# A change to a kernel

A Trainium2 kernel in raw Bass. Each change is traced through the code before it is run; then its result is given, and at the end why.

## The inputs

From the reference program:

~~~python
D_MODEL = 1024
BATCH = 1
SEQ = 256
DEPTH = 2
DEC_BATCH = 8
DEC_SEQ = 4
PAST_LEN = 1024
PAGE_SIZE = 128
N_A_LAYERS = DEPTH // 2
N_B_LAYERS = DEPTH - N_A_LAYERS
N_DENSE = (DEPTH + 1) // 2
N_MOE = DEPTH // 2
A_HEADS = 8
A_DQK = D_MODEL // (2 * A_HEADS)
A_DV = D_MODEL // A_HEADS
A_CHUNK = 64
GATE_CAP = 15.0
A_PROJ = A_HEADS * (2 * A_DQK + 2 * A_DV + 2)
B_HEADS = 8
Q_LORA = 384
KV_LORA = 256
NOPE_DIM = 128
ROPE_DIM = 64
B_DV = 128
ROPE_THETA = 10000.0
Q_BLOCK = 128
SOFTMAX_SCALE = (NOPE_DIM + ROPE_DIM) ** -0.5
D_FF = 2752
N_EXPERTS = 8
TOP_K = 2
D_FF_EXPERT = 3584
EPS = 1e-6
kernel_name = "yoco_mlstm_mla_moe_step"
~~~

The reference program's inputs, by name, type and shape:

~~~text
x_prompt: float32 [1, 256, 1024]
x_sample: float32 [8, 4, 1024]
state_C: float32 [1, 8, 8, 64, 128]
state_n: float32 [1, 8, 8, 64]
state_m: float32 [1, 8, 8]
cache_ckv: float32 [80, 128, 256]
cache_krope: float32 [80, 128, 64]
page_table: int32 [8, 8]
g_norm_a: float32 [1, 1024]
w_in_a: float32 [1, 1024, 3088]
b_gate_a: float32 [1, 16]
g_head_a: float32 [1, 8, 128]
w_out_a: float32 [1, 1024, 1024]
g_kv: float32 [1024]
w_dkv: float32 [1024, 320]
g_ckv: float32 [256]
w_uk: float32 [256, 8, 128]
w_uv: float32 [256, 8, 128]
g_norm_b: float32 [1, 1024]
w_dq: float32 [1, 1024, 384]
g_q: float32 [1, 384]
w_uq: float32 [1, 384, 1536]
w_o_b: float32 [1, 1024, 1024]
g_ffn_d: float32 [1, 1024]
w_gate_d: float32 [1, 1024, 2752]
w_up_d: float32 [1, 1024, 2752]
w_down_d: float32 [1, 2752, 1024]
g_ffn_m: float32 [1, 1024]
w_router: float32 [1, 1024, 8]
w_gate_m: float32 [1, 8, 1024, 3584]
w_up_m: float32 [1, 8, 1024, 3584]
w_down_m: float32 [1, 8, 3584, 1024]
g_final: float32 [1024]
~~~

## The kernel

This version passes the check below. Parts that the changes do not touch are left out, as marked.

~~~python
from contextlib import ExitStack
import concourse.bass as bass
from concourse import mybir
# ... lines 4 to 9 stand in the diff
TP = 256
NB, NS = 8, 4
TS = NB * NS
T = TP + TS
TOK = [(0, P, 0), (P, P, 1), (TP, TS, 2)]
# ... lines 15 to 18 left out
NOPE, ROPE = 128, 64
CKV = 256
CT = CKV // P
# ... lines 22 to 29 left out
FLAST = FF - (FT - 1) * P
E = 8
FE = 3584
CW = 512
CE = FE // CW
# ... lines 35 to 40 stand in the diff
ITEMS = E + EXTRA
GAINS = [("g_norm_a", DC), ("g_head_a", H), ("g_ffn_d", DC), ("g_kv", DC), ("g_norm_b", DC), ("g_ffn_m", DC),
         ("g_ckv", CT), ("g_q", QT)]
G0, GROWS = {}, 0
for _name, _rows in GAINS:
# ... lines 46 to 49 left out
MCONSTS = [("tri", P), ("iota", P), ("eidx", 2 * E), ("kbase", 2 * E), ("valid", 3)]
C0, CCOLS = {}, 0
for _name, _cols in CONSTS:
    C0[_name] = (CCOLS, _cols)
    CCOLS += _cols
M0, MCOLS = {}, 0
# ... lines 56 to 61 stand in the diff
    ALU = mybir.AluOpType
    ACT = mybir.ActivationFunctionType
    AX = mybir.AxisListType
    with ExitStack() as ctx:
        ctx.enter_context(nc.allow_non_contiguous_dma(reason="state vectors and gate biases: a few KiB in all"))
        def sb(name, shape, dt=F32):
# ... lines 68 to 74 stand in the diff
        gT = sb("gT", [P, GROWS])
        wg = sb("wg", [P, DC, 2 * H])
        cols = sb("cols", [P, 16])
# ... lines 78 to 84 stand in the diff
        def c(name, rows=P):
            a, n = C0[name]
# ... lines 87 to 93 stand in the diff
            n = 1
            for d in dims:
                n *= d
            v = arena[0:rows, at:at + n]
            if len(dims) == 2:
                return v.rearrange("p (a b) -> p a b", a=dims[0])
            if len(dims) == 3:
                return v.rearrange("p (a b d) -> p a b d", a=dims[0], b=dims[1])
            return v
        ident, ones = c("ident"), c("ones")
        xtok = area(0, 3, D)
# ... lines 105 to 145 left out
        ukT = area(11040, H, CKV)
        ctk = [area(13248 + 2560 * k, NPG, CKV) for k in range(2)]
        crk = [area(13248 + 2560 * k + NPG * CKV, NPG, ROPE) for k in range(2)]
        acc_sq = area(0, DC, T)
        def stdv(k):
# ... lines 151 to 159 stand in the diff
        gfin = area(11296, D)
        sl = [area(12320, CW), area(12832, CW)]
        rt = area(13344, 1600)
        lg, mk, gt, pos = (rt[:, 24 * k:24 * (k + 1)].rearrange("p (a b) -> p a b", a=3) for k in range(4))
        oh1, oh2, top = (rt[:, 96 + 24 * k:120 + 24 * k].rearrange("p (a b) -> p a b", a=3) for k in range(3))
# ... lines 165 to 170 left out
        nf = rt[:, 352:360]
        p48 = rt[:, 360:408].rearrange("p (a b) -> p a b", a=3)
        idu = sb("idu", [P, 3, 8], U32)
        names = """ld_const ld_x ld_gain ld_tiny ld_wg ld_state ld_ac ld_pages ld_wr ld_gf
            gt_full gt_ready bg_ready x_full x_ready sq_ready ss_full std_ready xn_ready
            ga_full ga_free gd_full gd_free gates_full lf_ready rows_ready uT_full uT_ready e_ready
            qe_ready inter_full inter_tok inter_ready s_full D_made exp_done W_made nd_full em_done h_made kd_made
            st_full st_free hsq_ready hss_full hstd_ready y_ready stored
            ckv_raw ckv_ready kr_ready cq_raw cq_ready ss2_full std2_ready sq2_ready
# ... lines 180 to 190 stand in the diff
            return w[:, c0:c0 + n].rearrange("(c p) n -> p c n", p=P)
        def chunk(name, w, c0, n):
            k = w.shape[0] // P
            chunks.append((name, [(k, n, 0, P, rows_of(w, c0, n))]))
# ... lines 195 to 197 left out
        for n in range(2):
            chunk(f"o{n}", w_in, 2 * hq + hv + n * CW, CW)
        for n in range(2):
            chunk(f"v{n}", w_in, 2 * hq + n * CW, CW)
        for n in range(2):
            chunk(f"out{n}", w_out, n * CW, CW)
        FCH = [(n * CW, min(CW, FF - n * CW)) for n in range((FF + CW - 1) // CW)]
# ... lines 205 to 218 left out
        chunk("uv", i["w_uv"].rearrange("c h n -> c (h n)"), 0, hv)
        for n in range(2):
            chunk(f"wo{n}", i["w_o_b"][0], n * CW, CW)
        NPRE = len(chunks)
        CH = {name: n for n, (name, _) in enumerate(chunks)}
        arrive, slot_sum = [], [0] * SLOTS
        for n, (_, parts) in enumerate(chunks):
            slot_sum[n % SLOTS] += 16 * len(parts)
            arrive.append(slot_sum[n % SLOTS])
        release = {}
# ... lines 229 to 242 stand in the diff
            n_ga, n_gd = [0], [0]
            def arrived(name):
                pe.wait_ge(w_full[CH[name] % SLOTS], arrive[CH[name]])
            def out_a():
# ... lines 247 to 255 left out
            def done_a(ins, last_of=None):
                ins.then_inc(S["ga_full"], 1)
                if last_of:
                    release[CH[last_of]] = (S["ga_full"], n_ga[0])
            def done_d(ins, last_of=None):
                ins.then_inc(S["gd_full"], 1)
                if last_of:
                    release[CH[last_of]] = (S["gd_full"], n_gd[0])
            def product(o, pairs):
                for n, (w, x) in enumerate(pairs):
                    ins = pe.matmul(o, w, x, start=(n == 0), stop=(n == len(pairs) - 1))
                return ins
            def sum_squares(k, chunks_, sq, first):
                if k:
                    pe.wait_ge(S["std_ready"], k)
                for m in range(chunks_):
                    pe.wait_ge(S["sq_ready"], first + m + 1)
# ... lines 273 to 288 left out
            w = wview("k0", DC, CW)
# ... lines 290 to 298 left out
            product(bank[4][0:H, 0:T], [(wg[:, k, 0:H], xn[:, k, :]) for k in range(DC)])
            product(bank[5][0:H, 0:T], [(wg[:, k, H:2 * H], xn[:, k, :]) for k in range(DC)]).then_inc(S["gates_full"], 1)
            arrived("q0")
            w = wview("q0", DC, CW)
            for m in range(HP):
                o = out_a()
                ins = product(o[:, 0:T], [(w[:, k, m * P:(m + 1) * P], xn[:, k, :]) for k in range(DC)])
                done_a(ins, "q0" if m == HP - 1 else None)
            for m in range(DC):
                name = f"o{m // 4}"
                arrived(name)
                w = wview(name, DC, CW)
                o = out_a()
                ins = product(o[:, 0:T], [(w[:, k, (m % 4) * P:(m % 4 + 1) * P], xn[:, k, :]) for k in range(DC)])
                done_a(ins, name if m % 4 == 3 else None)
            for n in range(2):
                name = f"v{n}"
                arrived(name)
                w = wview(name, DC, CW)
                for t0, tn, tt in TOK:
                    o = out_d()
                    ins = product(o[0:tn, :], [(xn[:, k, t0:t0 + tn], w[:, k, :]) for k in range(DC)])
# ... lines 321 to 366 left out
            def attend(h):
                if h:
                    pe.wait_ge(S["h_made"], h)
                pe.matmul(bank[4][:, 0:T], ident[0:H, h:h + 1].to_broadcast([H, P]), rA, start=True,
                          stop=True).then_inc(S["m_full"], 1)
# ... lines 372 to 492 left out
            def up_q(h):
# ... lines 494 to 500 left out
                ins = product(o[0:ROPE, 0:T], [(w[:, k, a + NOPE:a + NOPE + ROPE], cq[:, k, :]) for k in range(QT)])
# ... lines 502 to 549 left out
            def cache_transposes(b):
                pe.wait_ge(ck_full[b % 2], 16 * 2 * NPG * (b // 2 + 1))
                for g in range(6):
# ... lines 553 to 555 left out
                    part, half = g // 2, g % 2
                    for pg in range(4):
                        page = half * 4 + pg
                        src = ctk[b % 2][:, page, part * P:(part + 1) * P] if part < CT else crk[b % 2][:, page, :]
                        rows = P if part < CT else ROPE
                        ins = pe.transpose(bank[n % 2][0:rows, pg * P:(pg + 1) * P], src, ident)
# ... lines 562 to 610 left out
            arrived("uv")
            w = wview("uv", CT, hv)
            for h in range(H):
                o = out_d()
                product(o[:, TP:T].rearrange("p (b s) -> p b s", s=NS),
                        [(w[:, k, h * DV:(h + 1) * DV], qls[:, k, :, h * NS:(h + 1) * NS]) for k in range(CT)])
                ins = product(o[:, 0:TP], [(w[:, k, h * DV:(h + 1) * DV], qlat[:, k, h, :]) for k in range(CT)])
                done_d(ins, "uv" if h == H - 1 else None)
            heads_out = n_gd[0]
            for m in range(DC):
                name = f"wo{m // 4}"
                arrived(name)
                w = wview(name, DC, CW)
# ... lines 624 to 632 left out
            for t0, tn, tt in TOK:
                ins = product(bank[4][0:tn, tt * E:(tt + 1) * E], [(xn[:, k, t0:t0 + tn], wg[:, k, 0:E]) for k in range(DC)])
            ins.then_inc(S["lg_full"], 1)
            for src in (xn, xT):
                for t0, tn, tt in TOK:
                    for half in range(2):
                        o = out_d()
                        for q in range(4):
                            ins = pe.transpose(o[0:tn, q * P:(q + 1) * P], src[:, half * 4 + q, t0:t0 + tn], ident)
# ... lines 642 to 644 left out
            pe.wait_ge(S["ld_gf"], 32)
            tri = mc("tri")
            for t0, tn, tt in TOK:
                ins = product(bank[4][:, 32 + tt * E:32 + (tt + 1) * E],
                              [(ones, mk[:, s, :]) for s in range(tt)] + [(tri, mk[:, tt, :])])
            ins = product(bank[4][:, 64:64 + E], [(ones, mk[:, s, :]) for s in range(3)])
            ins.then_inc(S["rank_full"], 1)
            def gather(half):
                for q in range(4):
                    m = half * 4 + q
                    for t0, tn, tt in TOK:
                        ins = pe.matmul(bank[6 + half][:, q * P:(q + 1) * P], xtk[0:tn, tt, m * P:(m + 1) * P],
                                        Pm[0:tn, tt, :], start=(tt == 0), stop=(tt == 2))
                ins.then_inc(S["misc_full"], 1)
            pe.wait_ge(S["p_made"], 1)
            gather(0)
            gather(1)
# ... lines 662 to 683 stand in the diff
                    for q in range(KD):
# ... lines 685 to 700 stand in the diff
                free(0)
                for t0, tn, tt in TOK:
                    ins = pe.transpose(bank[6][:, t0:t0 + tn], Pg[0:tn, tt, :], ident[0:tn, 0:tn])
                ins.then_inc(S["misc_full"], 1)
                for j in range(CE - 1):
                    gate(j + 1)
                    turn(j)
                    up(j + 1)
                    down(j)
                turn(CE - 1)
                pe.wait_ge(S["p_made"], it + 2)
                free(1 + CE)
                gather(0)
                down(CE - 1)
                free(2 + CE)
                gather(1)
                pe.wait_ge(S["y_free"], it + 2)
                for u, (t0, tn, tt) in enumerate(TOK):
                    for half in range(2):
                        n = 1 + CE + 2 + 2 * u + half
                        free(n)
                        pe.matmul(bank[6 + n % 2][0:tn, :], PTg[:, t0:t0 + tn], ysb[:, half * CW:(half + 1) * CW],
                                  start=True, stop=True).then_inc(S["misc_full"], 1)
        @block.vector
        def _(v):
            chain = [0]
            def link(ins):
                chain[0] += 1
                ins.then_inc(S["dchain"], 1)
                v.wait_ge(S["dchain"], chain[0])
# ... lines 731 to 737 left out
            def normalise(k, chunks_, src, gname, dst, ready, first=True, every=True):
                if first:
                    v.wait_ge(S["std_ready"], k + 1)
                    link(v.reciprocal(stdv(k), stdv(k)))
                for m in range(chunks_):
                    ins = v.scalar_tensor_tensor(out=dst[:, m, :], in0=src[:, m, :], scalar=gain(gname, m),
                                                 in1=stdv(k), op0=ALU.mult, op1=ALU.mult)
# ... lines 745 to 749 left out
            v.tensor_scalar(tiny[:, 2:4], tiny[:, 0:2], 1.0 / CAP, None, ALU.mult).then_inc(S["bg_ready"], 1)
# ... lines 751 to 763 left out
            link(v.tensor_scalar(rU, rU, CAP, None, ALU.mult))
            link(v.tensor_scalar(rE, rE, -1.0, None, ALU.mult))
# ... lines 766 to 771 left out
            link(v.tensor_tensor(rU, rU, rA, ALU.subtract))
# ... lines 773 to 776 left out
            link(v.tensor_scalar(rE[:, 0:TP], rU[:, 0:TP], rM[:, TP - 1:TP], None, ALU.subtract))
            for t in range(NS):
                link(v.tensor_tensor(step(rE, t), step(rU, t), step(rM, NS - 1), ALU.subtract))
            zt = rZ[:, 0:TS].rearrange("p (b s) -> p b s", s=NS)
            for t in range(NS):
                link(v.tensor_tensor(zt[:, :, t], m0, step(rM, t), ALU.subtract))
            link(v.tensor_tensor(rZ[:, TS:TS + NB], m0, step(rM, NS - 1), ALU.subtract))
# ... lines 784 to 786 left out
            link(v.tensor_scalar(rA, rA, -1.0, None, ALU.mult))
            v.tensor_scalar(rM, rM, -1.0, None, ALU.mult).then_inc(S["rows_ready"], 1)
# ... lines 789 to 799 left out
            v.tensor_tensor(qdiag, qT[:, :, TP:T].rearrange("p j (b s) -> p j b s", s=NS),
                            eI[:, :, :].rearrange("p j (b s) -> p j b s", s=NS), ALU.mult).then_inc(S["qe_ready"], 1)
            for t0, tn, tt in TOK:
                o = in_d()
                free_d(v.tensor_tensor(Ke[0:tn, tt, :].rearrange("p (h k) -> p h k", h=H),
                                       o[0:tn, :].rearrange("p (h k) -> p h k", h=H),
                                       uT[0:tn, tt, H:2 * H].unsqueeze(2).to_broadcast([tn, H, DK]), ALU.mult))
# ... lines 807 to 829 left out
            for h in range(H):
# ... lines 831 to 836 left out
                v.tensor_tensor(Wt[:, 0:TP + P], Dh[h % 2][:, 0:TP + P], s[:, 0:TP + P], ALU.mult)
                v.tensor_tensor(Wt[0:TS, TP + P:WM], Dh[h % 2][0:TS, TP + P:WM], s[0:TS, TP + P:WM],
                                ALU.mult).then_inc(S["W_made"], 1)
# ... lines 840 to 843 left out
                link(v.scalar_tensor_tensor(out=den, in0=den, scalar=-1.0, in1=den, op0=ALU.mult, op1=ALU.max))
                link(v.tensor_tensor(den, den, bank[4][:, 0:T], ALU.max))
                link(v.reciprocal(den, den))
                v.tensor_tensor(xn[:, h, 0:TP], bank[5][:, 0:TP], den[:, 0:TP], ALU.mult)
                link(v.tensor_tensor(inN[:, h, :], bank[5][:, TP:T], inN[:, h, :], ALU.add))
                v.tensor_tensor(xn[:, h, TP:T], inN[:, h, :], den[:, TP:T], ALU.mult).then_inc(S["h_made"], 1)
# ... lines 850 to 855 left out
            def mask_keys(b):
                v.tensor_scalar(kmb[b % 2], Ke[0:TS, 2, :], c("bsel", TS)[:, b:b + 1], None, ALU.mult).then_inc(S["kd_made"], 1)
# ... lines 858 to 873 left out
            for h in range(H):
                v.wait_ge(S["hstd_ready"], h + 1)
                link(v.reciprocal(den, bank[4 + h % 2][:, 0:T]))
                link(v.scalar_tensor_tensor(out=xn[:, h, :], in0=xn[:, h, :], scalar=gain("g_head_a", h), in1=den,
                                            op0=ALU.mult, op1=ALU.mult))
                v.tensor_tensor(oT[:, h, :], oT[:, h, :], xn[:, h, :], ALU.mult).then_inc(S["y_ready"], 1)
# ... lines 880 to 886 left out
            for f in range(FT):
# ... lines 888 to 890 left out
                free_d(v.tensor_tensor(hT[0:rows, f, :], sg[f % 2][0:rows, :], o[0:rows, 0:T], ALU.mult))
            residual()
            normalise(2, DC, xT, "g_kv", hn, "xn_ready")
            normalise(2, DC, xT, "g_norm_b", xn, "xn_ready", first=False)
# ... lines 895 to 899 left out
            def rotate(n, src):
                v.wait_ge(S["rot_full"], n)
                v.tensor_tensor(rt2, bank[4][0:ROPE, 0:T], c("sin", ROPE), ALU.mult)
                link(v.tensor_tensor(src, src, c("cos", ROPE), ALU.mult))
# ... lines 904 to 929 left out
            def softmax_max(n, s, rows, mask_at, mask):
                mx, nb = (cols[0:rows, 4 * k + n % 2:4 * k + n % 2 + 1] for k in range(2))
# ... lines 932 to 935 left out
                v.tensor_scalar(nb, mx, -SCALE, None, ALU.mult).then_inc(S["max_ready"], 1)
            def reciprocal_sum(n, rows):
                sm = cols[0:rows, 8 + n % 2:9 + n % 2]
# ... lines 939 to 947 left out
            for u, (h, q) in enumerate(units):
                keys = (q + 1) * P
                p = prob2[u % 2][:, 0:keys]
                v.tensor_scalar(p, p, reciprocal_sum(u, P), None, ALU.mult).then_inc(S["p_ready"], 1)
# ... lines 952 to 959 left out
            def cache_evac(b):
                for g in (1, 3, 5):
                    n = 6 * b + g
                    v.wait_ge(S["tp_full"], n + 1)
                    part, half = g // 2, g % 2
                    if part < CT:
                        ins = v.tensor_copy(cacheT[:, part, half * 512:(half + 1) * 512], bank[1][:, :])
                    else:
                        ins = v.tensor_copy(cacheR[:, half * 512:(half + 1) * 512], bank[1][0:ROPE, :])
# ... lines 969 to 974 left out
            for b in range(NB):
# ... lines 976 to 988 left out
                v.tensor_scalar(osb, bank[3][0:TS, 0:CKV], rs, None, ALU.mult).then_inc(S["os_ready"], 1)
# ... lines 990 to 995 left out
            for dst in (xtk, acc):
                for t0, tn, tt in TOK:
                    for half in range(2):
                        o = in_d()
                        free_d(v.tensor_copy(dst[0:tn, tt, half * CW:(half + 1) * CW], o[0:tn, :]))
            v.wait_ge(S["lg_full"], 1)
            v.wait_ge(S["ld_gf"], 32)
            link(v.memset(rt[:, 0:408], 0.0))
            link(v.tensor_copy(lg[:, 0:2, :], bank[4][:, 0:2 * E].rearrange("p (a b) -> p a b", a=2)))
            link(v.tensor_copy(lg[0:TS, 2, :], bank[4][0:TS, 2 * E:3 * E]))
# ... lines 1006 to 1009 left out
            iota8 = mc("iota")[:, 0:E].unsqueeze(1).to_broadcast([P, 3, E])
            link(v.tensor_tensor(oh1, iota8, idf[:, :, 0:1].to_broadcast([P, 3, E]), ALU.is_equal))
            link(v.tensor_tensor(oh2, iota8, idf[:, :, 1:2].to_broadcast([P, 3, E]), ALU.is_equal))
            link(v.tensor_tensor(mk, oh1, oh2, ALU.add))
            v.tensor_tensor(mk, mk, mc("valid").unsqueeze(2).to_broadcast([P, 3, E]), ALU.mult).then_inc(S["mask_ready"], 1)
            v.tensor_tensor(gk[:, :, 1:2], top[:, :, 1:2], top[:, :, 0:1], ALU.subtract).then_inc(S["mask_ready"], 1)
            v.wait_ge(S["gk_exp"], 1)
            link(v.tensor_scalar(gk[:, :, 0:1], gk[:, :, 1:2], 1.0, None, ALU.add))
            link(v.reciprocal(gk[:, :, 0:1], gk[:, :, 0:1]))
            link(v.tensor_tensor(gk[:, :, 1:2], gk[:, :, 1:2], gk[:, :, 0:1], ALU.mult))
            link(v.tensor_tensor(oh1, oh1, gk[:, :, 0:1].to_broadcast([P, 3, E]), ALU.mult))
            link(v.tensor_tensor(oh2, oh2, gk[:, :, 1:2].to_broadcast([P, 3, E]), ALU.mult))
# ... lines 1022 to 1025 left out
            link(v.tensor_tensor(pos, pos, mk, ALU.mult))
            link(v.tensor_scalar(pos, pos, -1.0, None, ALU.add))
            link(v.tensor_copy(posI[:, :, 0:E], pos))
            link(v.tensor_copy(gateI[:, :, 0:E], gt))
            def one_hots(item):
                for tt in range(3):
                    v.tensor_scalar(Pm[:, tt, :], mc("iota"), posI[:, tt, item], None, ALU.is_equal)
                    ins = v.tensor_scalar(Pg[:, tt, :], mc("iota"), posI[:, tt, item], gateI[:, tt, item],
                                          ALU.is_equal, ALU.mult)
                return ins
            one_hots(slice(0, 1)).then_inc(S["p_made"], 1)
            two = lambda a: a.unsqueeze(2).to_broadcast([P, E, 2])
# ... lines 1038 to 1043 stand in the diff
                link(v.scalar_tensor_tensor(out=sel, in0=cum, scalar=float(j), in1=fl, op0=ALU.is_equal, op1=ALU.mult))
                link(v.tensor_tensor(s16, sel, mc("eidx"), ALU.mult))
                link(v.reduce_sum(nf[:, 1 + j:2 + j], s16, AX.X))
                link(v.tensor_tensor(s16, sel, mc("kbase"), ALU.mult))
                link(v.reduce_sum(nf[:, 6:7], s16, AX.X))
                for src, dst in ((pos, posI), (gt, gateI)):
                    link(v.tensor_tensor(p48.rearrange("p a (e k) -> p a e k", k=2),
                                         src.unsqueeze(3).to_broadcast([P, 3, E, 2]),
# ... lines 1052 to 1089 stand in the diff
                        v.wait_ge(S["misc_full"], base + n + 1)
                        a = acc[0:tn, tt, half * CW:(half + 1) * CW]
                        v.tensor_tensor(a, a, bank[6 + n % 2][0:tn, :], ALU.add).then_inc(S["misc_free"], 1)
            v.memset(cols[0:1, 14:15], 0.0).then_inc(S["acc_done"], 1)
            for t0, tn, tt in TOK:
                v.wait_ge(S["fin_ss"], tt + 1)
                s = cols[0:tn, 8 + tt:9 + tt]
                link(v.reciprocal(s, s))
                v.scalar_tensor_tensor(out=acc[0:tn, tt, :], in0=acc[0:tn, tt, :], scalar=s, in1=gfin[0:tn, :],
                                       op0=ALU.mult, op1=ALU.mult).then_inc(S["fin_ready"], 1)
        @block.scalar
        def _(a):
# ... lines 1102 to 1107 left out
            def link(ins):
                n_link[0] += 1
                ins.then_inc(S["achain"], 1)
                a.wait_ge(S["achain"], n_link[0])
# ... lines 1112 to 1115 left out
            def squares(chunks_, src, dst, sem_, first):
                for m in range(chunks_):
                    a.wait_ge(S[sem_], first + m + 1)
                    a.activation(dst[:, m, :], src[:, m, :], ACT.Square).then_inc(S["sq_ready"], 1)
# ... lines 1120 to 1124 left out
            root(0, D)
# ... lines 1126 to 1131 left out
            for m in range(HP):
                o = in_a()
                a.activation(qT[:, m, :], o[:, 0:T], ACT.Copy, scale=DK ** -0.5).then_inc(S["ga_free"], 1)
# ... lines 1135 to 1142 left out
            for h in range(H):
                a.wait_ge(S["D_made"], h + 1)
                a.activation(Dh[h % 2], Dh[h % 2], ACT.Exp).then_inc(S["exp_done"], 1)
                a.wait_ge(S["m_full"], h + 1)
# ... lines 1147 to 1160 left out
            root(1, D)
            for f in range(FT):
# ... lines 1163 to 1166 left out
                a.activation(sg[f % 2][0:rows, :], o[0:rows, 0:T], ACT.Silu).then_inc(S["ga_free"], 1)
            squares(DC, xT, xn, "gd_free", GD_CKV - DC)
            root(2, D)
# ... lines 1170 to 1175 left out
            for h in range(H):
# ... lines 1177 to 1180 left out
                a.activation(qn[h % 2], o[:, 0:T], ACT.Copy).then_inc(S["ga_free"], 1)
                o = in_a()
                a.activation(rtmp[h % 2], o[0:ROPE, 0:T], ACT.Copy).then_inc(S["ga_free"], 1)
            def col(k, n, rows=P):
                return cols[0:rows, 4 * k + n % 2:4 * k + n % 2 + 1]
# ... lines 1186 to 1191 left out
            def cache_evac(b):
                for g in (0, 2, 4):
                    a.wait_ge(S["tp_full"], 6 * b + g + 1)
                    part, half = g // 2, g % 2
                    if part < CT:
                        ins = a.activation(cacheT[:, part, half * 512:(half + 1) * 512], bank[0][:, :], ACT.Copy)
                    else:
                        ins = a.activation(cacheR[:, half * 512:(half + 1) * 512], bank[0][0:ROPE, :], ACT.Copy)
# ... lines 1200 to 1206 left out
                    cache_evac(b + 1)
            squares(DC, xT, acc_sq, "gd_free", GD_MOE - DC)
            root(5, D)
            a.wait_ge(S["mask_ready"], 2)
# ... lines 1211 to 1221 stand in the diff
                link(a.activation(xtk[0:tn, tt, :], acc[0:tn, tt, :], ACT.Square, accum_out=s))
                a.activation(s, s, ACT.Sqrt, bias=c("eps", tn), scale=1.0 / D).then_inc(S["fin_ss"], 1)
        @block.gpsimd
        def _(g):
# ... lines 1226 to 1232 left out
            g.dma_start(wg[:, :, 0:E], rows_of(i["w_router"][0], 0, E)).then_inc(S["ld_wr"], 16)
# ... lines 1234 to 1244 left out
            for n, (dst_c, dst_r) in enumerate(((out[5][0], out[6][0]), (out[10], out[11]))):
                for dst, a0, a1 in ((dst_c, 0, CKV), (dst_r, CKV, CKV + ROPE)):
                    if n == 0:
                        g.dma_start(dst.rearrange("(t p) c -> p t c", p=P), ctok[:, 0:2, a0:a1]).then_inc(S["kv_stored"], 16)
                    else:
                        g.dma_start(dst.rearrange("b s c -> (b s) c"), ctok[0:TS, 2, a0:a1]).then_inc(S["kv_stored"], 16)
# ... lines 1251 to 1257 stand in the diff
            sp.dma_start(xtok[:, 0, :], i["x_prompt"][0, 0:P, :]).then_inc(S["ld_x"], 16)
            sp.dma_start(xtok[:, 1, :], i["x_prompt"][0, P:TP, :]).then_inc(S["ld_x"], 16)
            sp.dma_start(xtok[0:TS, 2, :], i["x_sample"].rearrange("b s d -> (b s) d")).then_inc(S["ld_x"], 16)
            sp.dma_start(cs[:, :], i["const"]).then_inc(S["ld_const"], 16)
            for name, rows in GAINS:
                src = i[name][0] if len(i[name].shape) > 1 else i[name]
                if len(src.shape) == 1:
                    src = src.rearrange("(r n) -> r n", n=P)
                sp.dma_start(Dh[0][G0[name]:G0[name] + rows, 0:P], src).then_inc(S["ld_gain"], 16)
            def load_cache(b):
                with sp.Fori(0, NPG) as j:
                    page = sp.value_load(pages[0:1, bass.ds(j + b * NPG, 1)], min_val=0, max_val=i["cache_ckv"].shape[0] - 1)
                    sp.dma_start(ctk[b % 2][:, bass.ds(j, 1), :],
                                 i["cache_ckv"][bass.ds(page, 1), :, :].rearrange("g p c -> p g c")).then_inc(ck_full[b % 2], 16)
                    sp.dma_start(crk[b % 2][:, bass.ds(j, 1), :],
                                 i["cache_krope"][bass.ds(page, 1), :, :].rearrange("g p c -> p g c")).then_inc(ck_full[b % 2], 16)
            for n, (name, parts) in enumerate(chunks):
                if name == "dd4":
                    sp.wait_ge(S["stored"], 16 * STORES_A)
                    sp.wait_ge(S["ld_pages"], 16)
                    load_cache(0)
                    load_cache(1)
                if n >= SLOTS:
                    sp.wait_ge(*release[n - SLOTS])
# ... lines 1282 to 1325 stand in the diff
                sp.dma_start(dst, acc[0:tn, tt, :]).then_inc(S["outs"], 16)
            sp.wait_ge(S["outs"], 48)
            sp.wait_ge(S["stored"], 16 * STORES_A)
GA_FFN = HP + DC
# ... lines 1330 to 1335 left out
def shape_constants():
# ... lines 1337 to 1340 left out
    parts = {
        "ident": np.eye(P), "ones": np.ones((P, P)), "rot": np.zeros((P, ROPE)), "bsel": np.zeros((P, NB)),
        "eps": np.full((P, 1), EPS), "one": np.ones((P, 1)),
# ... lines 1344 to 1346 left out
    parts["smask"] = np.where((x[None, :] // NS == NB - 1) & (x[None, :] % NS <= r[:, None] % NS), 0.0, NEG)
    half = ROPE // 2
    parts["rot"][half + np.arange(half), np.arange(half)] = -1.0
    parts["rot"][np.arange(half), half + np.arange(half)] = 1.0
    parts["bsel"][t, t // NS] = 1.0
    pos = np.concatenate([np.arange(TP), PAST + t % NS]).astype(f)
    inv = (f(10000.0) ** (-np.arange(half, dtype=f) / f(half))).astype(f)
    ang = (pos[:, None] * inv[None, :]).astype(f)
    for name, fn in (("cos", np.cos), ("sin", np.sin)):
        tab = fn(ang).astype(f).T
        parts[name] = np.concatenate([tab, tab, np.zeros((P - ROPE, T))])
    const = np.concatenate([parts[n] for n, _ in CONSTS], axis=1).astype(f)
    m = {
        "tri": np.where(r[:, None] <= r[None, :], 1.0, 0.0), "iota": np.tile(r, (P, 1)),
        "eidx": np.tile(np.arange(2 * E) // 2, (P, 1)), "kbase": np.tile(P * (1 + np.arange(2 * E) % 2), (P, 1)),
        "valid": np.stack([np.ones(P), np.ones(P), r < TS], axis=1),
    }
    mconst = np.concatenate([m[n] for n, _ in MCONSTS], axis=1).astype(f)
    tri = np.where(r[:, None] <= r[None, :], 0.0, NEG)
    own = np.full((P, TS), NEG)
# ... lines 1367 to 1372 left out
    return {"const": const, "mconst": mconst, "aconst": aconst}
_INS = """x_prompt x_sample state_C state_n state_m cache_ckv cache_krope page_table g_norm_a w_in_a b_gate_a g_head_a
    w_out_a g_kv w_dkv g_ckv w_uk w_uv g_norm_b w_dq g_q w_uq w_o_b g_ffn_d w_gate_d w_up_d w_down_d g_ffn_m w_router
    w_gate_m w_up_m w_down_m g_final""".split()
_OUTS = [(1, TP, D), (NB, NS, D), (1, 1, H, DK, DV), (1, 1, H, DK), (1, 1, H), (1, TP, CKV), (1, TP, ROPE),
         (1, NB, H, DK, DV), (1, NB, H, DK), (1, NB, H), (NB, NS, CKV), (NB, NS, ROPE)]
def kernel(**inputs):
# ... lines 1380 to 1385 left out
    for name, value in named.items():
        array = np.ascontiguousarray(value)
        arrays[f"in_{name}"] = array
        handles[name] = nc.dram_tensor(f"in_{name}", array.shape, mybir.dt.from_np(array.dtype), kind="ExternalInput").ap()
    outs = [nc.dram_tensor(f"out_{n}", shape, F32, kind="ExternalOutput").ap() for n, shape in enumerate(_OUTS)]
# ... lines 1391 to 1393 left out
~~~

## The check

Each version is built for the chip and then run in the instruction-level simulator with its race detector on. The run must end, and the outputs must be finite and agree with the reference within bounds. A version can fail by a data race, a semaphore race, a deadlock, NaN or inf, wrong values, a read of memory that it has not written, or a refusal by the build. The simulator fills memory that was never written with NaN and refuses most reads of bytes that still belong to an earlier tile. The race detector takes semaphore waits and drains, with what follows from them, as order. Queue order serves between TensorE's matmuls and transposes, except in the row-tile case below; on another engine it does not order a compute instruction's write after an earlier compute instruction's read, whatever the distance. It also counts as data races, when nothing orders them, two engines on one PSUM bank and 32-partition quadrant, reads included; two matmuls from different row tiles of one tiling mode into one bank and quadrant; and two Pool instructions in which different Q7 cores both read or both write the same 16 partitions, the cores being counted from each operand's start partition. A wait on an engine's compute instruction covers its earlier compute instructions. Most reads of SBUF or PSUM bytes last written under another tensor's name are refused, padding included.

## Change 1, to the kernel above

~~~diff
--- before.py
+++ after.py
@@ -4,6 +4,7 @@
 F32 = mybir.dt.float32
 I32 = mybir.dt.int32
 U32 = mybir.dt.uint32
+F32R = mybir.dt.float32r
 P = 128
 D = 1024
 DC = D // P
@@ -35,6 +36,13 @@
 KD = CW // P
 SLOTS = 7
 SLOTW = DC * CW
+ARENA = 18368
+HALFW = SLOTW // 2
+HALVES = 7
+STAGES = 3
+ORDER = [("gate", 0), ("up", 0)] + [(kind, j + (kind != "down")) for j in range(CE - 1) for kind in ("gate", "up", "down")]
+ORDER += [("down", CE - 1)]
+IH = 2 * len(ORDER)
 EPS = 1e-6
 NEG = -1e30
 EXTRA = 4
@@ -56,6 +64,7 @@
 for _name, _cols in MCONSTS:
     M0[_name] = (MCOLS, _cols)
     MCOLS += _cols
+MAT = 13800
 WM = TP + P + TS
 ACOLS = WM + HP * P
 def build(nc, i, out):
@@ -68,7 +77,11 @@
             return ctx.enter_context(nc.sbuf_tensor(name, shape, dt))
         def sem(name):
             return ctx.enter_context(nc.semaphore(name))
-        ring = sb("ring", [P, SLOTS, SLOTW])
+        with nc.sbuf_tensor("ring", [P, SLOTS, SLOTW], F32) as ring:
+            pass
+        mring = sb("mring", [P, HALVES, HALFW])
+        sb("gap", [P, 4 * SLOTW - HALVES * HALFW])
+        wpart = sb("wpart", [P, STAGES, 2, HALFW], F32R)
         xT = sb("xT", [P, DC, T])
         xn = sb("xn", [P, DC, T])
         cs = sb("cs", [P, CCOLS])
@@ -78,7 +91,11 @@
         tiny = sb("tiny", [H, 32])
         ints = sb("ints", [1, 8], I32)
         pages = sb("pages", [1, NB * NPG], I32)
-        arena = sb("arena", [P, 18368])
+        with nc.sbuf_tensor("arena", [P, ARENA], F32) as arena:
+            pass
+        sb("below", [P, ARENA - 2 * D - 4 * CW])
+        xgp = sb("xgp", [P, 2, D], F32R)
+        hhp = sb("hhp", [P, 2, 2, CW], F32R)
         bank = [ctx.enter_context(nc.psum_tensor(f"bank{n}", [P, 512], F32)) for n in range(5)]
         wide = ctx.enter_context(nc.psum_tensor("wide", [P, 3 * 512], F32))
         bank += [wide[:, 512 * n:512 * (n + 1)] for n in range(3)]
@@ -87,7 +104,7 @@
             return cs[0:rows, a:a + n]
         def mc(name):
             a, n = M0[name]
-            return arena[:, 15000 + a:15000 + a + n]
+            return arena[:, MAT + a:MAT + a + n]
         def gain(name, k):
             return gT[:, G0[name] + k:G0[name] + k + 1]
         def area(at, *dims, rows=P):
@@ -151,9 +168,8 @@
             return den if k == 0 else area(9600 if 2 <= k <= 4 else 6912, T)
         acc = area(0, 3, D)
         xtk = area(3072, 3, D)
-        xg = area(6144, DC, P)
+        xg = [xgp[:, part, :].rearrange("p (a b) -> p a b", a=DC) for part in range(2)]
         hh = [area(7168, CW), area(7680, CW)]
-        hhT = [area(8192, CW), area(8704, CW)]
         ysb = area(9216, D)
         Pm, Pg = area(10240, 3, P), area(10624, 3, P)
         PTg = area(11008, T)
@@ -180,11 +196,12 @@
             uk_ready qn_ready rr_ready qr_ready rot_full ql_ready
             sc_full max_ready p_exp p_ready pt_full pt_ready ol_full ol_ready av_full os_ready tp_full tpa_free tpd_free
             lg_full mask_ready rank_full tables_ready p_made
-            g_full u_full d_done silu_done gu_done misc_full m_full xg_ready gk_exp acc_done fin_ss kv_stored misc_free y_full y_free
+            hi_ready lo_ready used silu_done hh_hi xg_hi gu_done misc_full m_full xg_ready gk_exp acc_done fin_ss kv_stored misc_free y_full y_free
             dchain achain fin_sq fin_ready outs""".split()
         S = {n: sem(n) for n in names}
         ck_full = [sem("ck_full0"), sem("ck_full1")]
         w_full = [sem(f"w_full{k}") for k in range(SLOTS)]
+        half_full = [sem(f"half_full{k}") for k in range(HALVES)]
         w_in, w_out = i["w_in_a"][0], i["w_out_a"][0]
         chunks = []
         def rows_of(w, c0, n):
@@ -229,14 +246,15 @@
         def wview(name, k, n):
             s = CH[name] % SLOTS
             return ring[:, s, 0:k * n].rearrange("p (c n) -> p c n", c=k)
-        def moe_slot(k):
-            n = NPRE + k
-            s = n % SLOTS
-            before = sum(1 for m in range(k) if (NPRE + m) % SLOTS == s)
-            return s, slot_sum[s] + 16 * (before + 1)
         SHARED = 1 + CE + 2 + 6
-        PER_ITEM = 3 * CE
-        SLOT_STEP = 16 * PER_ITEM // SLOTS
+        def place(h):
+            return (h + 2) % HALVES
+        def loaded(it, h):
+            return (half_full[place(h % IH)], it * (16 * IH // HALVES) + 16 * (h // HALVES + 1))
+        def stage(h):
+            return h % STAGES
+        def after(kind, j):
+            return STAGES + 2 * (ORDER.index((kind, j)) + 1)
         block = ctx.enter_context(nc.Block())
         @block.tensor
         def _(pe):
@@ -662,22 +680,30 @@
             pe.wait_ge(S["tables_ready"], 1)
             n_items = pe.value_load(ints[0:1, 0:1], min_val=E, max_val=ITEMS)
             with pe.Fori(0, n_items) as it:
-                def slot(k, a):
-                    s, v = moe_slot(k)
-                    pe.wait_ge(w_full[s], it * SLOT_STEP + v)
-                    return ring[:, s, :].rearrange("p (c n) -> p c n", c=a)
+                def parts(h, a):
+                    pe.wait_ge(S["lo_ready"], it * IH + h + 1)
+                    return [wpart[:, stage(h), part, :].rearrange("p (c n) -> p c n", c=a) for part in range(2)]
+                def split_product(o, x, w, start, stop):
+                    pe.matmul(o, x[0], w[0], start=start, stop=False)
+                    pe.matmul(o, x[1], w[0], start=False, stop=False)
+                    return pe.matmul(o, x[0], w[1], start=False, stop=stop)
                 def free(use):
                     if use == 11:
                         pe.wait_ge(S["xg_ready"], it + 2)
                     else:
                         pe.wait_ge(S["misc_free"], it * (SHARED - 1) + (max(1, use) if use <= 10 else use - 1))
+                def rows(kind, j, o):
+                    for half in range(2):
+                        w = parts(2 * ORDER.index((kind, j)) + half, DC // 2)
+                        for q in range(DC // 2):
+                            m = half * DC // 2 + q
+                            ins = split_product(o, [x[:, m, :] for x in xg], [p[:, q, :] for p in w], m == 0, m == DC - 1)
+                        ins.then_inc(S["used"], 1)
                 def gate(j):
                     pe.wait_ge(S["gu_done"], it * CE + 1 + max(0, j - 1))
-                    w = slot(3 * j, DC)
-                    product(bank[j % 2][:, :], [(xg[:, q, :], w[:, q, :]) for q in range(DC)]).then_inc(S["g_full"], 1)
+                    rows("gate", j, bank[j % 2][:, :])
                 def up(j):
-                    w = slot(3 * j + 1, DC)
-                    product(bank[2 + j % 2][:, :], [(xg[:, q, :], w[:, q, :]) for q in range(DC)]).then_inc(S["u_full"], 1)
+                    rows("up", j, bank[2 + j % 2][:, :])
                 def turn(j):
                     pe.wait_ge(S["gu_done"], it * CE + 1 + j + 1)
                     free(1 + j)
@@ -685,16 +711,19 @@
                         ins = pe.transpose(bank[6 + (1 + j) % 2][:, q * P:(q + 1) * P], hh[j % 2][:, q * P:(q + 1) * P], ident)
                     ins.then_inc(S["misc_full"], 1)
                 def down(j):
-                    w = slot(3 * j + 2, KD)
                     pe.wait_ge(S["misc_free"], it * (SHARED - 1) + j + 3)
                     if j == 0:
                         pe.wait_ge(S["y_free"], it + 1)
-                    for q in range(KD):
-                        for half in range(2):
-                            ins = pe.matmul(bank[4 + half][:, :], hhT[j % 2][:, q * P:(q + 1) * P],
-                                            w[:, q, half * CW:(half + 1) * CW],
-                                            start=(j == 0 and q == 0), stop=(j == CE - 1 and q == KD - 1))
-                    ins.then_inc(S["d_done"], 1)
+                    for half in range(2):
+                        w = parts(2 * ORDER.index(("down", j)) + half, KD // 2)
+                        for q in range(KD // 2):
+                            m = half * KD // 2 + q
+                            for n in range(2):
+                                ins = split_product(bank[4 + n][:, :],
+                                                    [hhp[:, j % 2, part, m * P:(m + 1) * P] for part in range(2)],
+                                                    [p[:, q, n * CW:(n + 1) * CW] for p in w],
+                                                    j == 0 and m == 0, j == CE - 1 and m == KD - 1)
+                        ins.then_inc(S["used"], 1)
                 pe.wait_ge(S["xg_ready"], it + 1)
                 gate(0)
                 up(0)
@@ -1038,6 +1067,7 @@
             link(v.tensor_tensor(fl.rearrange("p (e k) -> p e k", k=2), two(cnt),
                                  mc("kbase").rearrange("p (e k) -> p e k", k=2), ALU.is_gt))
             link(v.tensor_tensor_scan(cum, fl, mc("kbase"), 0.0, ALU.add, ALU.min))
+            link(v.memset(nf, 0.0))
             link(v.tensor_scalar(nf[:, 0:1], cum[:, 2 * E - 1:2 * E], float(E), None, ALU.add))
             link(v.tensor_tensor(cum, cum, fl, ALU.subtract))
             for j in range(EXTRA):
@@ -1052,38 +1082,50 @@
                                          sel.rearrange("p (e k) -> p e k", k=2).unsqueeze(1).to_broadcast([P, 3, E, 2]), ALU.mult))
                     link(v.reduce_sum(dst[:, :, E + j:E + j + 1], p48, AX.X))
                 link(v.tensor_scalar(posI[:, :, E + j], posI[:, :, E + j], nf[:, 6:7], None, ALU.subtract))
-            v.tensor_copy(ints[0:1, 0:5], nf[0:1, 0:5]).then_inc(S["tables_ready"], 1)
+            v.tensor_copy(ints[0:1, 0:2 + EXTRA], nf[0:1, 0:2 + EXTRA]).then_inc(S["tables_ready"], 1)
             v.wait_ge(S["tables_ready"], 1)
             n_items = v.value_load(ints[0:1, 0:1], min_val=E, max_val=ITEMS)
-            def take_tokens(value):
-                for half, taken in ((0, "misc_free"), (1, "xg_ready")):
-                    v.wait_ge(S["misc_full"], value + half)
-                    v.tensor_copy(xg[:, 4 * half:4 * half + 4, :].rearrange("p a b -> p (a b)"),
-                                  bank[6 + half][:, :]).then_inc(S[taken], 1)
-            v.wait_ge(S["kv_stored"], 64)
-            take_tokens(1)
+            def low(dst, src, high):
+                return v.tensor_tensor(dst, src, high.bitcast(F32), ALU.subtract)
+            def take_tokens(half, count):
+                v.wait_ge(S["xg_hi"], count)
+                cut = slice(half * CW, (half + 1) * CW)
+                low(xgp[:, 1, cut], bank[6 + half][:, :], xgp[:, 0, cut]).then_inc(S[("misc_free", "xg_ready")[half]], 1)
+            def split(it, h):
+                v.wait_ge(S["hi_ready"], it * IH + h + 1)
+                low(wpart[:, stage(h), 1, :], mring[:, place(h % IH), :], wpart[:, stage(h), 0, :]).then_inc(S["lo_ready"], 1)
+            take_tokens(0, 1)
+            take_tokens(1, 2)
             v.memset(cols[0:1, 12:13], 0.0).then_inc(S["gu_done"], 1)
+            v.memset(cols[0:1, 15:16], 0.0).then_inc(S["used"], STAGES)
             v.memset(cols[0:1, 13:14], 0.0).then_inc(S["y_free"], 1)
+            for h in range(STAGES):
+                split(0, h)
             with v.Fori(0, n_items) as it:
                 base = it * SHARED + 2
-                v.wait_ge(S["misc_full"], base + 1)
-                v.tensor_copy(PTg, bank[6][:, 0:T]).then_inc(S["misc_free"], 1)
-                one_hots(bass.ds(it + 1, 1)).then_inc(S["p_made"], 1)
-                for j in range(CE):
-                    v.wait_ge(S["silu_done"], it * CE + j + 1)
-                    v.wait_ge(S["u_full"], it * CE + j + 1)
-                    v.tensor_tensor(hh[j % 2], sl[j % 2], bank[2 + j % 2][:, :], ALU.mult).then_inc(S["gu_done"], 1)
-                    v.wait_ge(S["misc_full"], base + 1 + j + 1)
-                    if j >= 2:
-                        v.wait_ge(S["d_done"], it * CE + j - 1)
-                    v.tensor_copy(hhT[j % 2], bank[6 + (1 + j) % 2][:, :]).then_inc(S["misc_free"], 1)
-                v.wait_ge(S["misc_full"], base + 1 + CE + 1)
-                v.tensor_copy(xg[:, 0:4, :].rearrange("p a b -> p (a b)"), bank[6][:, :]).then_inc(S["misc_free"], 1)
-                v.wait_ge(S["d_done"], it * CE + CE)
-                v.tensor_copy(ysb[:, 0:CW], bank[4][:, :])
-                v.tensor_copy(ysb[:, CW:D], bank[5][:, :]).then_inc(S["y_free"], 1)
-                v.wait_ge(S["misc_full"], base + 1 + CE + 2)
-                v.tensor_copy(xg[:, 4:8, :].rearrange("p a b -> p (a b)"), bank[7][:, :]).then_inc(S["xg_ready"], 1)
+                for h in range(STAGES, IH + STAGES):
+                    split(it, h)
+                    for j in range(CE):
+                        first = 2 * ORDER.index(("up", j))
+                        if h == first + 3:
+                            v.wait_ge(S["silu_done"], it * CE + j + 1)
+                            v.wait_ge(S["used"], it * IH + after("up", j))
+                            v.tensor_tensor(hh[j % 2], sl[j % 2], bank[2 + j % 2][:, :], ALU.mult).then_inc(S["gu_done"], 1)
+                        if h == first + 5:
+                            v.wait_ge(S["hh_hi"], it * CE + j + 1)
+                            low(hhp[:, j % 2, 1, :], bank[6 + (1 + j) % 2][:, :], hhp[:, j % 2, 0, :]).then_inc(S["misc_free"], 1)
+                    if h == 6:
+                        v.wait_ge(S["misc_full"], base + 1)
+                        v.tensor_copy(PTg, bank[6][:, 0:T]).then_inc(S["misc_free"], 1)
+                        one_hots(bass.ds(it + 1, 1)).then_inc(S["p_made"], 1)
+                    if h == IH - 1:
+                        take_tokens(0, it * 2 + 3)
+                    if h == IH:
+                        v.wait_ge(S["used"], it * IH + after("down", CE - 1))
+                        v.tensor_copy(ysb[:, 0:CW], bank[4][:, :])
+                        v.tensor_copy(ysb[:, CW:D], bank[5][:, :]).then_inc(S["y_free"], 1)
+                    if h == IH + 1:
+                        take_tokens(1, it * 2 + 4)
                 for u, (t0, tn, tt) in enumerate(TOK):
                     for half in range(2):
                         n = 1 + CE + 2 + 2 * u + half
@@ -1211,11 +1253,37 @@
             a.activation(gk[:, :, 1:2], gk[:, :, 1:2], ACT.Exp).then_inc(S["gk_exp"], 1)
             a.wait_ge(S["tables_ready"], 1)
             n_items = a.value_load(ints[0:1, 0:1], min_val=E, max_val=ITEMS)
+            def take_tokens(half, full, count):
+                a.wait_ge(S["misc_full"], full)
+                a.activation(xgp[:, 0, half * CW:(half + 1) * CW], bank[6 + half][:, :], ACT.Copy).then_inc(S["xg_hi"], 1)
+            def split(it, h):
+                a.wait_ge(*loaded(it, h))
+                a.wait_ge(S["used"], it * IH + h + 1)
+                a.activation(wpart[:, stage(h), 0, :], mring[:, place(h % IH), :], ACT.Copy).then_inc(S["hi_ready"], 1)
+            a.wait_ge(S["kv_stored"], 64)
+            take_tokens(0, 1, 1)
+            take_tokens(1, 2, 2)
+            for n in (NPRE - 4, NPRE - 3, NPRE - 2):
+                a.wait_ge(*release[n])
+            for h in range(STAGES):
+                a.wait_ge(*loaded(0, h))
+                a.activation(wpart[:, stage(h), 0, :], mring[:, place(h), :], ACT.Copy).then_inc(S["hi_ready"], 1)
             with a.Fori(0, n_items) as it:
-                for j in range(CE):
-                    a.wait_ge(S["g_full"], it * CE + j + 1)
-                    a.wait_ge(S["gu_done"], it * CE + 1 + max(0, j - 1))
-                    a.activation(sl[j % 2], bank[j % 2][:, :], ACT.Silu).then_inc(S["silu_done"], 1)
+                for h in range(STAGES, IH + STAGES):
+                    split(it, h)
+                    for j in range(CE):
+                        first = 2 * ORDER.index(("gate", j))
+                        if h == first + 3:
+                            a.wait_ge(S["used"], it * IH + after("gate", j))
+                            a.wait_ge(S["gu_done"], it * CE + 1 + max(0, j - 1))
+                            a.activation(sl[j % 2], bank[j % 2][:, :], ACT.Silu).then_inc(S["silu_done"], 1)
+                        if h == 2 * ORDER.index(("up", j)) + 5:
+                            a.wait_ge(S["misc_full"], it * SHARED + 2 + 1 + j + 1)
+                            a.activation(hhp[:, j % 2, 0, :], bank[6 + (1 + j) % 2][:, :], ACT.Copy).then_inc(S["hh_hi"], 1)
+                    if h == IH - 1:
+                        take_tokens(0, it * SHARED + 2 + 1 + CE + 1, it * 2 + 3)
+                    if h == IH + 1:
+                        take_tokens(1, it * SHARED + 2 + 1 + CE + 2, it * 2 + 4)
             a.wait_ge(S["acc_done"], 1)
             for t0, tn, tt in TOK:
                 s = cols[0:tn, 8 + tt:9 + tt]
@@ -1251,7 +1319,7 @@
             NU = 2 * H
             g.wait_ge(S["ol_full"], NU + NB)
             g.dma_start(gfin, i["g_final"].rearrange("(a n) -> a n", a=1).to_broadcast([P, D])).then_inc(S["ld_gf"], 16)
-            g.dma_start(arena[:, 15000:15000 + MCOLS], i["mconst"]).then_inc(S["ld_gf"], 16)
+            g.dma_start(arena[:, MAT:MAT + MCOLS], i["mconst"]).then_inc(S["ld_gf"], 16)
             g.wait_ge(S["kv_stored"], 64)
         @block.sync
         def _(sp):
@@ -1282,44 +1350,50 @@
                 for k, w, at, rows, src in parts:
                     dst = ring[0:rows, n % SLOTS, at:at + k * w].rearrange("p (c n) -> p c n", c=k)
                     sp.dma_start(dst, src).then_inc(w_full[n % SLOTS], 16)
-            kinds = ("g_full", "u_full", "d_done")
-            def expert_chunk(e, k):
-                w = i[("w_gate_m", "w_up_m", "w_down_m")[k % 3]][0]
-                j, a = k // 3, DC if k % 3 < 2 else KD
-                if k % 3 < 2:
-                    src = w[bass.ds(e, 1), :, j * CW:(j + 1) * CW].rearrange("e (c p) n -> p (e c) n", p=P)
+            def expert_half(e, h):
+                kind, j = ORDER[h // 2]
+                w, a, half = i[f"w_{kind}_m"][0], HALFW // CW if kind != "down" else KD // 2, h % 2
+                if kind != "down":
+                    src = w[bass.ds(e, 1), half * D // 2:(half + 1) * D // 2, j * CW:(j + 1) * CW]
                 else:
-                    src = w[bass.ds(e, 1), j * CW:(j + 1) * CW, :].rearrange("e (c p) n -> p (e c) n", p=P)
-                s = moe_slot(k)[0]
-                sp.dma_start(ring[:, s, :].rearrange("p (c n) -> p c n", c=a), src).then_inc(w_full[s], 16)
+                    src = w[bass.ds(e, 1), j * CW + half * CW // 2:j * CW + (half + 1) * CW // 2, :]
+                sp.dma_start(mring[:, place(h), :].rearrange("p (c n) -> p c n", c=a),
+                             src.rearrange("e (c p) n -> p (e c) n", p=P)).then_inc(half_full[place(h)], 16)
             def item_rest(it, e):
-                for k in range(SLOTS, PER_ITEM):
-                    b = k - SLOTS
-                    sp.wait_ge(S[kinds[b % 3]], it * CE + b // 3 + 1)
-                    expert_chunk(e, k)
-            def item_first(it, e):
-                for k in range(SLOTS):
-                    b = k + PER_ITEM - SLOTS
-                    sp.wait_ge(S[kinds[b % 3]], it * CE + b // 3 + 1)
-                    expert_chunk(e, k)
-            for k in range(SLOTS):
-                if NPRE + k - SLOTS == CH["uv"]:
+                h0 = 2 * ORDER.index(("down", 0))
+                for h in range(HALVES, IH):
+                    if h != h0:
+                        sp.wait_ge(S["lo_ready"], it * IH + h - HALVES + 1)
+                        expert_half(e, h)
+                    if h == h0 + 1:
+                        expert_half(e, h0)
+            def item_first(it, e, halves=range(HALVES)):
+                for h in halves:
+                    sp.wait_ge(S["lo_ready"], it * IH + IH + h - HALVES + 1)
+                    expert_half(e, h)
+            under = [NPRE - 7, NPRE - 7, NPRE - 6, NPRE - 6, NPRE - 5, NPRE - 1, NPRE - 1]
+            for h in range(HALVES):
+                if h == 5:
                     for b in range(2, NB):
                         sp.wait_ge(S["av_full"], b - 1)
                         load_cache(b)
-                sp.wait_ge(*release[NPRE + k - SLOTS])
-                expert_chunk(0, k)
+                sp.wait_ge(*release[under[h]])
+                expert_half(0, h)
             with sp.Fori(0, E - 1) as it:
                 item_rest(it, it)
                 item_first(it, it + 1)
             item_rest(E - 1, E - 1)
+            def expert(number):
+                return sp.value_load(ints[0:1, number], min_val=0, max_val=E - 1)
             sp.wait_ge(S["tables_ready"], 1)
             n_items = sp.value_load(ints[0:1, 0:1], min_val=E, max_val=ITEMS)
+            item_first(E - 1, expert(slice(1, 2)), range(STAGES))
             with sp.If(n_items > E):
                 with sp.Fori(E, n_items) as it:
-                    e = sp.value_load(ints[0:1, bass.ds(it - (E - 1), 1)], min_val=0, max_val=E - 1)
-                    item_first(it - 1, e)
+                    e, following = expert(bass.ds(it - (E - 1), 1)), expert(bass.ds(it - (E - 2), 1))
+                    item_first(it - 1, e, range(STAGES, HALVES))
                     item_rest(it, e)
+                    item_first(it, following, range(STAGES))
             for t0, tn, tt in TOK:
                 sp.wait_ge(S["fin_ready"], tt + 1)
                 dst = out[0][0, t0:t0 + tn, :] if tt < 2 else out[1].rearrange("b s d -> (b s) d")
~~~

### Trace

1. Hunks in order.
 - Constants: F32R, ARENA 18368, HALFW 2048, HALVES 7, STAGES 3, ORDER of 21 entries, so IH = 42. MAT = 13800.
 - SBUF: `ring` is opened and closed, then `mring`, `gap`, `wpart` cover it. `arena` likewise, then `below`, `xgp`, `hhp`. `xg` becomes two F32R views and `hhT` goes.
 - Semaphores: `g_full`, `u_full`, `d_done` go. `hi_ready`, `lo_ready`, `used`, `hh_hi`, `xg_hi` and seven `half_full` arrive.
 - PE: each product becomes three F32R matmuls per tile, with `used` per half.
 - DVE: `memset(nf)`, six ints copied, low parts subtracted. ACT: high parts copied, `kv_stored` wait taken over. Pool: mconst goes to MAT. SP: half-chunk loads and a one-item look-ahead of three halves.

2. Do the replacement tensors cover the old ones? 14336 + 2048 + 3·2·2048 = 28672 = 7·4096. Place p covers words 2048p onward, so places 0..6 lie in slots 0..3 (first half), and stage s is exactly slot 4+s. Arena: 14272 + 2048 + 2048 = 18368, so `xgp` is 14272..16320 and `hhp` 16320..18368. MCOLS = 128+128+16+16+3 = 291, so mconst ends at 14091, below `xgp`. The printed parts of `rt` end at 13344+408 = 13752, below 13800. Lines 165 to 170 are left out, but `memset(rt[:, 0:408])` agrees with that extent.

3. Who writes the new names before their first read? `mring` places are filled entirely by `expert_half` (4·512 or 2·1024 words). `wpart` and `xgp` part 0 come from ACT, and part 1 from DVE after `hi_ready` or `xg_hi`. `hhp` follows the same pattern. No printed arena view is read above 14272 in the expert phase. Names hold.

4. Are the old contents finished with? `under` maps halves 0,1 (places 2,3, slot 1) to NPRE-7, halves 2,3 (slot 2) to NPRE-6, half 4 (slot 3) to NPRE-5, halves 5,6 (places 0,1, slot 0) to NPRE-1. This needs NPRE ≡ 1 mod 7. ACT waits NPRE-4, -3, -2, which are then slots 4, 5, 6: consistent. Part of the chunk list is left out, so NPRE cannot be fully counted. The visible 2+2+2+2 chunks, 12 dense gate/up, eight column chunks of down, and eight MLA chunks would give 36 ≡ 1. The `xgp` bytes held `ctk`/`crk`; their readers on PE precede the gather whose `misc_full` ACT awaits. mconst at 13800 lies in `ctk[0]`, as 15000 did, behind `ol_full >= NU + NB`.

5. Does moving the cache loads to `h == 5` starve anything? Before it SP waits only for NPRE-7 to NPRE-5, and previously it also waited for NPRE-4 before loading. The new prefix is a subset. `uv` and `wo`, which need all batches, are waited on after the loads.

6. Load counts. `loaded(it, h)`: 96 per item and place, h=42 gives it·96+112 = (it+1)·96+16, place 2. `item_rest` at h=7 waits `lo_ready` ≥ 42it+1. Half 8 is skipped, h=9 waits 3 and then loads 9 and 8. Half 8 needs only 2. `item_first` waits 42it+36+h, exactly the low split of half 35+h. A place is reloaded only after DVE's split, which itself awaited ACT's read and ACT's full 16, so no two DMAs share a semaphore in flight.

7. Does the last item starve on halves 42..44? SP loads three halves of `following` after each extra item, and `item_first(E - 1, expert(slice(1, 2)), range(STAGES))` serves n=8. At n=12, it=11 reads ints[5]; the copy is now `0:2 + EXTRA` = 6 wide and `memset(nf)` makes nf[5] zero. nf[6] is the scratch and is not copied. The index is within 0..7.

8. `used`: DVE adds 3, PE adds 42 per item. Could a PE increment come before DVE's? PE's first matmul needs `lo_ready` ≥ 1, issued by DVE after the memset, and a wait covers earlier instructions. ACT's first wait is 4, thus 3+1. The Trainium skill, on its main page, speaks of compute semaphores by 1; whether the builder objects to 3 is not shown, which leaves a small risk. For half h the wait h+1 means PE consumed halves through h-3, the previous user of stage h%3, and 42%3 = 0 keeps this across items.

9. First trip by hand. ACT splits 3 (used 4), then silu 0 waits used ≥ 5: halves 0,1 done. DVE at h=5 waits silu 1, used ≥ 7 (halves 0..3, all split), makes hh0, gu_done 2. PE has passed the Pg transposes (misc_full 3), gate(1) with halves 4,5, then turn(0) at gu_done ≥ 2. DVE h=6 takes PTg. ACT h=7: split, `misc_full` ≥ 4, high of bank 7, then silu 1. DVE h=7: low, misc_free 3, which is down(0)'s wait.

10. Middle trip, j≥1: `up` begins at 6j. DVE makes hh at 6j+3 with used ≥ 6j+5. ACT at 6j+5 waits turn(j), which follows gate(j+1) with halves 6j+4, 6j+5. Is split 6j+5 published before that wait? ACT's copy is issued first, and DVE's split of 6j+5 precedes its `hh_hi` wait. No cycle. down(j-1) uses 6j+2, 6j+3 and needs the low made at 6j-1.

11. Last: silu 6 at 37, hh6 at 39, `hhp` high at 41 after down(5) and turn(6). Then gather(0): free(8) needs 8, which is hh5 freed. ACT's value it·16+11 is base+9, correct. down(6) needs misc_free 9 = 1+1+7. ACT split 42 needs 40 halves, DVE's ysb copy needs used 45, halves 40,41 being already split. gather(1), `y_free` it+2 and xg_ready it+2 follow; uses 10..15 are freed by counts 10, xg_ready, 11..14. No stall.

12. PSUM sharing of banks 6 and 7 by ACT and DVE: every DVE subtract waits `xg_hi` or `hh_hi`, and PE reuse waits `misc_free` or `xg_ready` from DVE, later than both reads. Banks 0..3 are protected by `gu_done` through gate(j), and 4,5 by `y_free`.

13. SBUF reuse: ACT overwrites `hhp` slot j%2 after misc_full of turn(j), issued behind down(j-2). `xgp` is overwritten after the gathers, behind all gates and ups. `hh[j%2]` follows DVE's earlier `hh_hi` wait for j-2. The removed `kv_stored` wait on DVE is inherited through `hi_ready`, before hh, PTg or ysb are written.

14. Operands: matmuls take F32R on both sides, produced with F32R outputs. `low` has one PSUM and one SBUF input. hi·hi + lo·hi + hi·lo omits only lo·lo, which is tiny. start holds only at m=0 of each bank (j=0 for down), stop only at the final product. Row slices 0/512 and 0/256 match `m`.

15. Weighing: no fault emerged. The riskiest new access is ACT writing `wpart[:, stage(h), 0, :]` over weights PE may be reading; `a.wait_ge(S["used"], it * IH + h + 1)` closes it. Remaining doubts are the unseen chunk count, hidden `rt` columns and the builder's view of F32R and an increment of 3. The forecast is a pass.

Verdict before the run: it passes the check (chance of passing: 82 in 100).

### Result

The version passed the check.

## Why change 1 passed

A near version deadlocked:

~~~text
DeadlockException: Deadlock detected!
simulate(): machine quiescent with 31 timeline(s) still parked — deadlock:
  core 0 I-2756: parked on SemWait { wait: SyncWait { sync_type: semaphore, id: 181, ant_name: Some("lo_ready"), wait_mode: sem_ge_reg, wait_value: None, wait_reg: Some("PE_tmp_2753") }, receive_overhead_ns: 29 }
  core 0 I-4851: parked on SemWait { wait: SyncWait { sync_type: semaphore, id: 187, ant_name: Some("misc_full"), wait_mode: sem_ge_reg, wait_value: None, wait_reg: Some("DVE_tmp_4848") }, receive_overhead_ns: 7 }
[cut]
~~~

From that version to this one:

~~~diff
--- before.py
+++ after.py
@@ -1104,7 +1104,4 @@
             with v.Fori(0, n_items) as it:
                 base = it * SHARED + 2
-                v.wait_ge(S["misc_full"], base + 1)
-                v.tensor_copy(PTg, bank[6][:, 0:T]).then_inc(S["misc_free"], 1)
-                one_hots(bass.ds(it + 1, 1)).then_inc(S["p_made"], 1)
                 for h in range(STAGES, IH + STAGES):
                     split(it, h)
@@ -1118,4 +1115,8 @@
                             v.wait_ge(S["hh_hi"], it * CE + j + 1)
                             low(hhp[:, j % 2, 1, :], bank[6 + (1 + j) % 2][:, :], hhp[:, j % 2, 0, :]).then_inc(S["misc_free"], 1)
+                    if h == 6:
+                        v.wait_ge(S["misc_full"], base + 1)
+                        v.tensor_copy(PTg, bank[6][:, 0:T]).then_inc(S["misc_free"], 1)
+                        one_hots(bass.ds(it + 1, 1)).then_inc(S["p_made"], 1)
                     if h == IH - 1:
                         take_tokens(0, it * 2 + 3)
~~~

The easiest place to break is where DVE waits for the transposed `Pg`. PE reaches that transpose only after `gate(0)` and `up(0)`, which consume halves 0 to 3. Through `parts`, half 3 of item 0 needs `lo_ready` ≥ 4. Before its loop DVE splits only `STAGES` = 3 halves.

In the near version DVE opened each item with `v.wait_ge(S["misc_full"], base + 1)`, ahead of `split(it, 3)`. For item 0 that asks for `misc_full` 3, while the two opening gathers give 2. PE waits for a fourth low part, and DVE waits for PE's transposes. The message shows this pair: I-2756 parked on `lo_ready` through a PE register, and I-4851 on `misc_full` through a DVE register. The register values are not printed, so item 0 is likely, by this count.

Here `if h == 6:` puts the wait after splits 3 to 6. `split(0, 6)` needs ACT's copy, which needs `used` ≥ 7, that is 3 + 4 consumed halves. Those are halves 0 to 3, already published, so PE can go on to the transposes. The copy into `PTg` frees bank 6 before `turn(1)` needs it, and counts towards the `misc_free` 3 that `down(0)` needs.

The deciding rule comes from the code: a wait must not precede the work that its producer needs. The message confirms it.

The trace in hindsight. The forecast was right. Step 9 decides it: halves 0 to 3 are split before DVE waits at `h == 6`, though it never asks what an earlier wait would do, and step 15 ranks another access as riskiest.

Step 10 is false for j = 1. Under "Middle trip, j≥1" it says down(j-1) "needs the low made at 6j-1", which gives 5. `up(0)` starts at half 2, so that low part is made at `h` = 2 + 5 = 7. It still precedes halves 8 and 9, used by `down(0)`.

Step 14 is false where it says that `low` has one PSUM and one SBUF input. That holds for the tokens and for `hhp`, but in DVE's `split` both inputs, `mring` and `wpart`, are in SBUF. Both start at partition 0, so the verdict is unaffected.

Step 4's count of 36 chunks rested on left-out lines, and step 2's extent of `rt` partly did. The pass settles, for this check, the doubts about F32R operands, the increment of 3, the chunk count and the hidden `rt` columns. Chip behaviour was not run.

To carry over. When a change makes one engine prepare operands for PE in a stream with a fixed look-ahead, count how many pieces PE consumes before each result that this engine waits for. Place the wait only after at least that many have been prepared; here four are needed and three come before the loop.
